# A change to a kernel

A Trainium2 kernel in Tile. Each change is traced through the code before it is run; then its result is given, and at the end why.

## The inputs

From the reference program:

~~~python
D_MODEL = 1024
BATCH = 1
SEQ = 128
DEPTH = 2
DEC_BATCH = 1
DEC_SEQ = 1024
PAST_LEN = 256
GRID_W = 64
N_EVEN = (DEPTH + 1) // 2
N_ODD = DEPTH // 2
DA_HEADS = 4
DA_QK = 64
DA_V = 2 * DA_QK
DA_WIDTH = DA_HEADS * DA_V
S5_WIDTH = D_MODEL - DA_WIDTH
S5_CH = 16
S5_GROUPS = S5_WIDTH // S5_CH
S5_STATE = 64
IN_WIDTH = 3 * DA_WIDTH + S5_WIDTH
POOL_WINDOWS = (2, 4, 8, 16)
POOL_GROUPS = len(POOL_WINDOWS)
POOL_CH = D_MODEL // POOL_GROUPS
FF_HIDDEN = 4 * D_MODEL
N_MOD = 6
ROPE_BASE = 10000.0
Q_BLOCK = 128
EPS = 1e-6
kernel_name = 'hybrid_diffattn_s5_pool_diffusion_step'
~~~

The reference program's inputs, by name, type and shape:

~~~text
x_prompt: float32 [1, 128, 1024]
x_sample: float32 [1, 1024, 1024]
cache_k: float32 [1, 1, 256, 4, 128]
cache_v: float32 [1, 1, 256, 4, 128]
state_s5: float32 [1, 1, 2, 32, 64, 2]
c: float32 [1, 1024]
c_ctx: float32 [1024]
mod_w: float32 [2, 1024, 6144]
mod_b: float32 [2, 6144]
norm_g: float32 [2, 2, 1024]
mix_w_in: float32 [1, 1024, 2048]
mix_w_out: float32 [1, 1024, 1024]
diff_lambda_qk: float32 [1, 4, 64]
diff_subln_g: float32 [1, 128]
s5_lambda_re: float32 [1, 2, 32, 64]
s5_lambda_im: float32 [1, 2, 32, 64]
s5_log_dt: float32 [1, 2, 32]
s5_b_re: float32 [1, 2, 32, 64, 16]
s5_b_im: float32 [1, 2, 32, 64, 16]
s5_c_re: float32 [1, 2, 32, 16, 64]
s5_c_im: float32 [1, 2, 32, 16, 64]
s5_d: float32 [1, 512]
s5_w_glu: float32 [1, 512, 512]
pool_w: float32 [1, 4, 256, 256]
pool_scale: float32 [1, 1024]
ff_w1: float32 [2, 1024, 4096]
ff_w2: float32 [2, 4096, 1024]
final_norm_g: float32 [1024]
~~~

## The kernel

This version passes the check below. Parts that the changes do not touch are left out, as marked.

~~~python
import math
import numpy as np
import concourse.bass as bass
import concourse.tile as tile
from concourse import mybir
from concourse.masks import make_identity
F32 = mybir.dt.float32
F32R = mybir.dt.float32r
I32 = mybir.dt.int32
AF = mybir.ActivationFunctionType
ALU = mybir.AluOpType
AX = mybir.AxisListType
PSUM = bass.MemoryType.PSUM
DRAM = bass.MemoryType.DRAM
D = 1024
KT = 8
TL, TX = 1024, 128
NTOK = TL + TX
NB = 3
BN = 384
HEADS = 4
PAST = 256
KEYS = TL + PAST
G = 32
C8 = 8
NCL, NCX = TL // C8, TX // C8
UC = NCL + 1 + NCX
SLOTS = UC + 1
FF = 4096
NFF = FF // 128
EPS = 1e-6
RB = 3
LAM_INIT = 0.8 - 0.6 * math.exp(-0.3 * 0)
WINDOWS = (2, 4, 8, 16)
MAGIC = 12582912.0
SEGS = [[(0, BN, 0)], [(0, BN, 0)], [(0, 256, 0), (256, BN, 1)]]
def build(nc, tc, a, o, probe=None):
    V, A, T, P = nc.vector, nc.scalar, nc.tensor, nc.gpsimd
    dma = nc.sync.dma_start
    def pr(name, ap):
        if probe is not None:
            probe(nc, name, ap)
    class Pool:
        def __init__(self, name, side=None, space=None, waits="tile"):
            kw = dict(name=name, bufs=1)
            if waits is not None:
                kw["reuse_waits"] = waits
            if space is not None:
                kw["space"] = space
            if side is not None:
                kw["side"] = side
            self.cm = tc.tile_pool(**kw)
            self.p = self.cm.__enter__()
        def __call__(self, shape, dt, name, bufs=1, tag=None):
            return self.p.tile(shape, dt, name=name, tag=tag or name, bufs=bufs)
        def close(self):
            self.cm.__exit__(None, None, None)
    def tt(e, out, x, y, op):
        e.tensor_tensor(out, x, y, op=op)
    def stt(e, out, x, s, y, op0, op1):
        e.scalar_tensor_tensor(out, x, s, y, op0=op0, op1=op1)
    dr = Pool("dram", space=DRAM, waits=None)
    uS = dr([512, C8, UC], F32, "uS")
    yS = dr([G, 128, UC], F32, "yS")
# ... lines 65 to 69 left out
    cS = dr([KT, 128, NTOK], F32, "cS")
    K = Pool("consts", side="left")
    ident = K([128, 128], F32, "ident")
# ... lines 73 to 84 left out
    def part(n, pat=None, **kw):
        v = pack[:, off[0]:off[0] + n]
        off[0] += n
        return v.rearrange(pat, **kw) if pat else v
# ... lines 89 to 95 left out
    dskip = part(4)
# ... lines 97 to 105 left out
    W = Pool("W", side="left")
    WA = [Pool("WA", side="left")]
    WB = [2]
    GB = [3]
    YB = [1]
    H = Pool("H", side="left")
    psn = Pool("psn", side="left", space=PSUM)
    def bcast(ap, shape):
        return ap.to_broadcast(shape)
    def table_set(name):
        return nc.scalar.preload_act_table_set(name)
    table_set("silu_and_others")
    IT = Pool("inT", side="right")
    inT = IT([128, G, 2, 128], F32, "inT")
    S = Pool("s5p", side="right")
# ... lines 121 to 131 left out
        V.tensor_scalar(k, t, 1.4426950408889634, MAGIC, op0=ALU.mult, op1=ALU.add)
# ... lines 133 to 136 left out
        V.tensor_scalar(p, r, cf[7], None, op0=ALU.mult)
        for i in (6, 5, 4, 3, 2, 1):
            stt(V, p, p, cf[i], r, ALU.add, ALU.mult)
        V.tensor_scalar(p, p, 1.0, None, op0=ALU.add)
        V.tensor_scalar(k, k, 127.0 + 8388608.0, None, op0=ALU.add)
        V.tensor_scalar(k.bitcast(I32), k.bitcast(I32), 23, None, op0=ALU.logical_shift_left)
# ... lines 143 to 165 left out
    V.tensor_scalar(kk, kk, MAGIC, None, op0=ALU.add)
# ... lines 167 to 169 left out
    c1 = 6.28125
# ... lines 171 to 181 left out
    tt(V, pw[:, :, 1], trig, mag[:, None, :].to_broadcast([128, 2, G]), ALU.mult)
    def cmul(e, ore, oim, xr, xi, yr, yi, tmp, neg_im=False):
        tt(e, ore, xr, yr, ALU.mult)
        tt(e, tmp, xi, yi, ALU.mult)
        tt(e, ore, ore, tmp, ALU.subtract)
        tt(e, oim, xr, yi, ALU.mult)
        tt(e, tmp, xi, yr, ALU.mult)
        tt(e, oim, oim, tmp, ALU.add)
# ... lines 190 to 212 left out
    tt(V, fden[:, 2], am1, lim, ALU.mult)
    tt(V, ff[:, 1], ff[:, 1], fden[:, 2], ALU.subtract)
    tt(V, ff, ff, fden[:, 0:1].to_broadcast([128, 2, G]), ALU.mult)
    bb = S([128, 2, G + 1, 16], F32, "bb")
    V.memset(bb[:, :, G], 0.0)
    big = S([128, 512], F32, "in_t", bufs=2)
    bgv = big.rearrange("p (g h) -> p g h", g=G)
    fb = lambda j: ff[:, j, :, None].to_broadcast([128, G, 16])
    cmul(V, bb[:, 0, :G], bb[:, 1, :G], fb(0), fb(1), braw[:, 0], braw[:, 1], bgv)
    pin = S([128, 2, C8, G], F32, "pin")
    pout = S([128, 2, C8, G], F32, "pout")
    V.tensor_copy(pin[0:64], pw[0:64, :, 0:8][:, :, ::-1])
    V.tensor_copy(pin[64:128], pw[64:128, :, 0:8])
    V.tensor_copy(pout[0:64], pw[0:64, :, 1:9])
    V.tensor_copy(pout[64:128], pw[64:128, :, 1:9][:, :, ::-1])
    A.activation(csil[:, :, 0:2], cs, AF.Silu)
    V.memset(csil[:, :, 2:32], 0.0)
    def mod_chunk(layer, n):
        gp = lambda shape, nm: psn(shape, F32, nm, bufs=GB[0], tag="g") if psn is not None else pT([128, 512], F32, "tp", bufs=2)
        pm = gp([128, 512], "pm")
        for k2 in range(4):
            raw = W([128, 2, 512], F32, "raw", bufs=RB)
            dma(raw, a["mod_w"][layer, n, k2])
            for j in range(2):
                k = 2 * k2 + j
                g = k % 4
                T.matmul(pm[32 * g:32 * g + 32], csil[:, k], raw[:, j], start=k < 4, stop=k >= 4,
                         tile_position=(0, 32 * g))
        ms = K([128, 512], F32, "ms", bufs=1)
        A.activation(ms, pm, AF.Copy)
        p2 = gp([128, 4, 2], "p2")
        p2 = p2 if psn is not None else p2[:, 0:8].rearrange("p (a b) -> p a b", a=4)
        for j in range(4):
            T.matmul(p2[:, j], ms[:, 128 * j:128 * j + 128], sel2, start=True, stop=True)
        tt(V, modc[layer][:, 4 * n:4 * n + 4], p2, modb[:, layer, 4 * n:4 * n + 4, None].to_broadcast([128, 4, 2]),
           ALU.add)
    def scale_vec(i):
        layer, half = divmod(i, 2)
        s = modc[layer][:, (3 * half + 1) * 8:(3 * half + 2) * 8]
        stt(V, avec[i], s, 1.0, ng[:, i, :, None].to_broadcast([128, KT, 2]), ALU.add, ALU.mult)
    def norm_stats(xb, sc, tag, nb=2):
        ps = psn([128, BN], F32, "nps", bufs=GB[0], tag="g")
        for k in range(KT):
            sq = sc([128, BN], F32, tag[0], bufs=nb)
            A.activation(sq, xb[:, k], AF.Square)
            g = k % 4
            T.matmul(ps[32 * g:32 * g + 32], ones32, sq, start=k < 4, stop=k >= 4, tile_position=(0, 32 * g))
        s4 = sc([128, BN], F32, tag[1], bufs=nb)
        A.activation(s4, ps, AF.Copy)
        pb = psn([128, BN], F32, "npb", bufs=GB[0], tag="g")
        T.matmul(pb, selbc, s4, start=True, stop=True)
        y = sc([128, BN], F32, tag[2], bufs=YB[0])
        A.activation(y, pb, AF.Ln, bias=epsc)
        A.activation(y, y, AF.Exp, scale=-0.5)
        u = sc([128, BN], F32, tag[1], bufs=nb)
        tt(V, u, y, y, ALU.mult)
        stt(V, u, pb, epsc, u, ALU.add, ALU.mult)
        V.tensor_scalar(u, u, -0.5, 1.5, op0=ALU.mult, op1=ALU.add)
        tt(V, y, y, u, ALU.mult)
        return y
    def norm_apply(b, xb, y, i, shift, sc, tag, hi, lo, nb=2):
        for k in range(KT):
            t = sc([128, BN], F32, tag, bufs=nb)
            for s0, s1, r in SEGS[b]:
                stt(V, t[:, s0:s1], xb[:, k, s0:s1], avec[i][:, k, r:r + 1], y[:, s0:s1], ALU.mult, ALU.mult)
                A.activation(hi[:, k, s0:s1], t[:, s0:s1], AF.Identity, bias=shift[:, k, r:r + 1])
                stt(V, lo[:, k, s0:s1], t[:, s0:s1], shift[:, k, r:r + 1], hi[:, k, s0:s1], ALU.add, ALU.subtract)
    def weights(src, shape, scale=None, nm="w"):
        raw = W(shape, F32, "raw", bufs=RB)
        dma(raw, src)
        hi = WA[0](shape, F32R, nm + "h", bufs=WB[0])
        lo = WA[0](shape, F32R, nm + "l", bufs=WB[0])
        if scale is None:
            A.activation(hi, raw, AF.Copy)
            tt(V, lo, raw, hi, ALU.subtract)
        else:
            A.activation(hi, raw, AF.Copy, scale=scale)
            stt(V, lo, raw, scale, hi, ALU.mult, ALU.subtract)
        return hi, lo
    def mm3(p, w, x, nk, order=None):
        n = 0
        for k in order or range(nk):
            for wi, xi in ((0, 0), (0, 1), (1, 0)):
                T.matmul(p, w[wi][:, k], x[xi][:, k], start=n == 0, stop=n == 3 * nk - 1)
                n += 1
    hb, wu = [], []
    shift0 = modc[0][:, 0:8]
    for b in range(NB):
        xb = X0([128, KT, BN], F32, "x0", bufs=2)
        if b == 0:
            mod_chunk(0, 0)
        for k in range(0, KT, 4):
            dma(xb[:, k:k + 4], a["x"][b][:, k:k + 4])
        if b == 0:
            for n in range(1, 4):
                mod_chunk(0, n)
            scale_vec(0)
        if b < 2:
            wu.append(weights(a["w_in"][b], [128, KT, 128]))
        y = norm_stats(xb, X0, ("sq", "sq", "y"), 3)
        hi = H([128, KT, BN], F32R, f"hi{b}")
        lo = H([128, KT, BN], F32R, f"lo{b}")
# ... lines 315 to 317 left out
    def table(e, src, pwr, g0):
        xri = S([128, 2, 4, C8, 16], F32, "in_ri", bufs=2)
        xr, xi = xri[:, 0], xri[:, 1]
        tmp = S([128, 512], F32, "in_t", bufs=2).rearrange("p (g s h) -> p g s h", g=4, s=C8)
        sh = [128, 4, C8, 16]
        q = lambda j: pwr[:, j, :, g0:g0 + 4].rearrange("p s g -> p g s")[:, :, :, None].to_broadcast(sh)
        w = lambda j: src[j][:, g0:g0 + 4, None, :].to_broadcast(sh)
        return xr, xi, tmp, q, w, e
# ... lines 326 to 373 left out
    R = Pool("mix", side="left")
    UM = Pool("um", side="left")
    ST = R([128, 2, G, SLOTS], F32, "ST")
    U = [R([128, 8, UC], F32, f"U{i}") for i in range(4)]
# ... lines 378 to 396 left out
    for g0 in range(0, G, 3):
        n = min(3, G - g0)
        for ri in range(2):
# ... lines 400 to 406 left out
            A.activation(s[64:128, :, NCL + 2:UC + 1], p[64:128, :n, NCL + 1:UC][:, :, ::-1], AF.Copy)
            V.memset(s[64:128, :, NCL + 1:NCL + 2], 0.0)
    pin_.close()
    IT.close()
    RP = Pool("rope", side="right")
    SO = Pool("s5o", side="right")
    cos = RP([128, NTOK], F32, "cos")
    sin = RP([128, NTOK], F32, "sin")
    dma(cos, a["cos"])
    dma(sin, a["sin"])
    rp = lambda shape, dt, name: RP(shape, dt, name, bufs=7, tag="rp")
    def scan_step(j):
        sh = [128, 2, G]
        if j < NCX:
            cur = ST[:, :, :, j:j + NCL + 2:NCL + 1]
            nxt = ST[:, :, :, j + 1:j + NCL + 3:NCL + 1]
            sh = sh + [2]
            ar, ai = ar8[:, :, :, None].to_broadcast(sh), ai8[:, :, :, None].to_broadcast(sh)
        else:
            cur, nxt, ar, ai = ST[:, :, :, j], ST[:, :, :, j + 1], ar8, ai8
        t1 = RP(sh, F32, "sc1", bufs=2)
        t2 = RP(sh, F32, "sc2", bufs=2)
        tt(V, t1, cur, ar, ALU.mult)
        tt(V, t2, cur[:, ::-1], ai, ALU.mult)
        tt(V, t1, t1, t2, ALU.add)
        tt(V, nxt, nxt, t1, ALU.add)
    pvt = Pool("pvt", side="right", space=PSUM)
    py = Pool("py", side="right", space=PSUM)
    def proj_tile(h, kind):
        w = weights(a["w_in"][4 + 3 * h + kind], [128, KT, 128], scale=0.125 if kind == 0 else None)
        for b in range(NB):
            p = pmm([128, BN], F32, "pmm", bufs=4)
            mm3(p, w, hb[b], KT)
            if kind < 2:
                cb, sb = cos[:, b * BN:(b + 1) * BN], sin[:, b * BN:(b + 1) * BN]
                zs = rp([128, BN], F32, "zs")
                A.activation(zs[0:64], p[64:128], AF.Copy)
                A.activation(zs[64:128], p[0:64], AF.Copy)
                t = rp([128, BN], F32, "rt")
                tt(V, t, p, cb, ALU.mult)
                tt(P, zs, zs, sb, ALU.mult)
                tt(P, t, t, zs, ALU.add)
                hi = rp([128, BN], F32R, "rhi")
                lo = rp([128, BN], F32R, "rlo")
                A.activation(hi, t, AF.Copy)
                tt(V, lo, t, hi, ALU.subtract)
                for i, x in enumerate((hi.bitcast(F32), lo.bitcast(F32))):
                    if kind == 0:
                        dma(qS[h, i].rearrange("x m r c -> (x m r) c")[:, b * BN:(b + 1) * BN], x)
                        continue
                    kd = kS[h, i].rearrange("x m r c -> (x m r) c")
                    if b < 2:
                        dma(kd[:, b * BN:(b + 1) * BN], x)
                    else:
                        dma(kd[:, 768:1024], x[:, 0:256])
                        dma(kd[:, KEYS:KEYS + TX], x[:, 256:384])
                if kind == 1 and b == 2:
                    dma(o["nk"][h], t[:, 256:384])
# ... lines 465 to 484 left out
        raw = rp([128, PAST], F32, "craw")
        dma(raw, a[("", "cache_k", "cache_v")[kind]][h])
        hi = rp([128, PAST], F32R, "chi")
        lo = rp([128, PAST], F32R, "clo")
# ... lines 489 to 495 left out
    def s5_out(oc):
        g0 = 4 * oc
        orr = SO([128, 4, 128], F32, "orr", bufs=2)
        oii = SO([128, 4, 128], F32, "oii", bufs=2)
        mt = SO([128, 4, 128], F32, "mt", bufs=2)
        dma(orr, oS[0, g0:g0 + 4].rearrange("g p m -> p g m"))
        dma(oii, oS[1, g0:g0 + 4].rearrange("g p m -> p g m"))
        dma(mt, mS[g0:g0 + 4].rearrange("g s h x -> (s h) g x"))
        yb = SO([128, 4, UC], F32, "yb", bufs=1)
        for g2 in range(2):
            gg = g0 + 2 * g2
            E = SO([128, 2, 2, UC], F32, "E", bufs=2)
            V.tensor_copy(E[0:64], ST[0:64, :, gg:gg + 2, 0:UC])
            A.activation(E[64:128, :, :, 0:NCL], ST[64:128, :, gg:gg + 2, 0:NCL][:, :, :, ::-1], AF.Copy)
            A.activation(E[64:128, :, :, NCL + 1:UC], ST[64:128, :, gg:gg + 2, NCL + 1:UC][:, :, :, ::-1], AF.Copy)
            V.memset(E[64:128, :, :, NCL:NCL + 1], 0.0)
            p = py([128, 2, UC], F32, "py", bufs=2)
            for j in range(2):
                gi = 2 * g2 + j
                g = g0 + gi
                T.matmul(p[:, j], mt[:, gi], U[g // 8][:, g % 8], start=True, stop=False)
                T.matmul(p[:, j], orr[:, gi], E[:, 0, j], start=False, stop=False)
                T.matmul(p[:, j], oii[:, gi], E[:, 1, j], start=False, stop=True)
            A.activation(yb[:, 2 * g2:2 * g2 + 2], p, AF.Copy)
        dma(yS[g0:g0 + 4].rearrange("g p c -> p g c"), yb)
    step = 0
    for i in range(12):
        proj_tile(*divmod(i, 3))
        if i < 8:
            for _ in range(16):
                scan_step(step)
                step += 1
        if i == 7:
            sfin = RP([128, 2, G], F32, "sfin")
            V.tensor_copy(sfin, ST[:, :, :, UC])
            dma(o["ns"], sfin)
        if i >= 8:
            s5_out(2 * (i - 8))
            s5_out(2 * (i - 8) + 1)
    assert step == NCL
    py.close()
    pvt.close()
    pmm.close()
    SO.close()
    RP.close()
    R.close()
    H.close()
    WA[0].close()
    GP = Pool("glu", side="left")
    WA[0] = GP
    AT = Pool("att", side="right")
    pS = Pool("pS", side="left", space=PSUM)
    ofs = {}
    last_exp = [None]
    SP = [pS([128, KEYS], F32, f"SP{m}") for m in range(2)]
    pT = Pool("pT", side="right", space=PSUM)
    work = [(h, qb) for h in range(HEADS) for qb in range(9)]
    hd, st = {}, {}
    def load_head(h):
        Q = [AT([128, NTOK], F32R, f"Q{m}", bufs=2) for m in range(2)]
        Kd = [AT([128, KEYS + TX], F32R, f"Kd{m}", bufs=2) for m in range(2)]
        Kl = AT([128, KEYS + TX], F32R, "Kl", bufs=2)
        Vv = [AT([128, 11, 128], F32R, f"V{m}", bufs=2) for m in range(2)]
        cast = nc.gpsimd.dma_start
        cast(Q[0], qS[h, :, :, 0])
        cast(Q[1][0:64], qS[h, 1, :, 1])
        cast(Q[1][64:128], qS[h, 0, :, 1])
        for m in range(2):
            for half in range(2):
                cast(Kd[m][64 * half:64 * half + 64], kS[h, 0, :, m])
        for m in range(2):
            cast(Kl[64 * m:64 * m + 64], kS[h, 1, :, m])
            cast(Vv[m], vS[h, m])
        l1 = AT([128, 9], F32, "l1", bufs=2)
        hd[h] = (Q, Kd, Kl, Vv, l1)
    def stage_a(i):
        h, qb = work[i]
        Q, Kd, Kl, Vv, l1 = hd[h]
        q0 = 128 * qb
        nm = AT([128, 2], F32, "nm", bufs=2)
        ll = AT([128, 2], F32, "ll", bufs=2)
        ee = []
        for m in range(2):
            if qb < 8:
                cuts, n, k0 = [0, 512, 1024, KEYS], KEYS, 0
            else:
                cuts, n, k0 = [0, TX], TX, KEYS
            pr_ = slice(64 * m, 64 * m + 64)
            for c0, c1 in zip(cuts[:-1], cuts[1:]):
                T.matmul(SP[m][:, c0:c1], Q[m][:, q0:q0 + 128], Kd[m][:, k0 + c0:k0 + c1],
                         start=True, stop=False)
                T.matmul(SP[m][:, c0:c1], Q[m][pr_, q0:q0 + 128], Kl[pr_, k0 + c0:k0 + c1],
                         start=False, stop=True)
            s = SP[m][:, 0:n]
            V.tensor_reduce(nm[:, m:m + 1], s, AX.X, ALU.max, negate=True)
            e = AT([128, KEYS], F32, f"e{m}", bufs=3 - m)
            last_exp[0] = A.activation(e[:, :n], s, AF.Exp, bias=nm[:, m:m + 1], accum_out=ll[:, m:m + 1])
            ee.append(e[:, :n])
        cf = AT([128, 1], F32, "cf", bufs=2)
        V.reciprocal(cf, ll[:, 1:2])
        V.tensor_scalar(cf, cf, ll[:, 0:1], lamn, op0=ALU.mult, op1=ALU.mult)
        V.tensor_copy(l1[:, qb:qb + 1], ll[:, 0:1])
        A.activation(ee[1], ee[1], AF.Identity, scale=cf)
        tt(P, ee[0], ee[0], ee[1], ALU.add)
        st[i] = ee[0]
    wt = {}
    def stage_b(i):
        h, qb = work[i]
        Q, Kd, Kl, Vv, l1 = hd[h]
        w = st.pop(i)
        odd = qb % 2 if qb < 8 else 0
        if odd == 0:
            wt[h] = [AT([128, 10, 256], F32R, f"wt{j}", bufs=1) for j in range(2)]
        wh, wl = wt[h]
        nk = 10 if qb < 8 else 1
        for k0 in range(0, nk, 4):
            n = min(4, nk - k0)
            pt = pT([128, 4, 128], F32, "tp", bufs=2)
            for j in range(n):
                T.transpose(pt[:, j], w[:, 128 * (k0 + j):128 * (k0 + j + 1)], ident)
            c = slice(128 * odd, 128 * odd + 128)
            A.activation(wh[:, k0:k0 + n, c], pt[:, :n], AF.Copy)
            tt(V, wl[:, k0:k0 + n, c], pt[:, :n], wh[:, k0:k0 + n, c], ALU.subtract)
        if odd == 0 and qb < 8:
            return
        N = 256 if qb < 8 else 128
        po = pT([128, 512], F32, "tp", bufs=2)
        n = 0
        for k in range(nk):
            kv = k if qb < 8 else 10
            for vi, wi in ((0, 0), (0, 1), (1, 0)):
                T.matmul(po[:, :N], Vv[vi][:, kv], wt[h][wi][:, k, :N], start=n == 0, stop=n == 3 * nk - 1)
                n += 1
        if h not in ofs:
            ofs[h] = AT([128, NTOK], F32, "of", bufs=1)
        A.activation(ofs[h][:, 128 * (qb - odd):128 * (qb - odd) + N], po[:, :N], AF.Copy)
    def head_norm(h):
        l1, of = hd[h][4], ofs[h]
        pv = pT([128, 512], F32, "tp", bufs=2)
        for b in range(NB):
            sq = AT([128, BN], F32, "osq", bufs=2)
            A.activation(sq, of[:, b * BN:(b + 1) * BN], AF.Square)
            for j in range(3):
                T.matmul(pv[:, 3 * b + j:3 * b + j + 1], sq[:, 128 * j:128 * j + 128], ones32[:, 0:1],
                         start=True, stop=True)
        vv = AT([128, 3, 9], F32, "vv", bufs=2)
        v, y, u = vv[:, 0], vv[:, 1], vv[:, 2]
        stt(V, v, l1, EPS * 128.0, l1, ALU.mult, ALU.mult)
        tt(V, v, v, pv[:, 0:9], ALU.add)
        V.tensor_scalar(v, v, 1.0 / 128.0, None, op0=ALU.mult)
        V.tensor_scalar(y.bitcast(I32), v.bitcast(I32), 1, None, op0=ALU.logical_shift_right)
        V.tensor_scalar(y.bitcast(I32), y.bitcast(I32), -1.0, float(0x5F3759DF), op0=ALU.mult, op1=ALU.add)
        for _ in range(4):
            tt(V, u, y, y, ALU.mult)
            tt(V, u, u, v, ALU.mult)
            V.tensor_scalar(u, u, -0.5, 1.5, op0=ALU.mult, op1=ALU.add)
            tt(V, y, y, u, ALU.mult)
        for b in range(NB):
            pb = pT([128, 512], F32, "tp", bufs=2)
            for j in range(3):
                T.matmul(pb[:, 128 * j:128 * j + 128], y[:, 3 * b + j:3 * b + j + 1].to_broadcast([128, 128]), ident,
                         start=True, stop=True)
            ob = of[:, b * BN:(b + 1) * BN]
            stt(V, ob, ob, sgc, pb[:, :BN], ALU.mult, ALU.mult)
            dma(cS[h][:, b * BN:(b + 1) * BN], ob)
    sgc = AT([128, 1], F32, "sgc")
    V.tensor_scalar(sgc, subg, 1.0 - LAM_INIT, None, op0=ALU.mult)
    ghi = GP([128, 4, NTOK], F32R, "ghi")
    glo = GP([128, 4, NTOK], F32R, "glo")
    def s5_gelu(i):
        for half in range(2):
            ts_ = slice(4 * half, 4 * half + 4)
            uf = GP([128, 4, UC], F32, "uf", bufs=1)
            yf = GP([128, 4, UC], F32, "yf", bufs=1)
            dma(uf, uS[128 * i:128 * i + 128, ts_])
            for g in range(8):
                dma(yf[16 * g:16 * g + 16], yS[8 * i + g].rearrange("(t x) c -> x t c", t=C8)[:, ts_])
            stt(V, yf, uf, dskip[:, i:i + 1], yf, ALU.mult, ALU.add)
            for (u0, u1, c0, c1) in ((0, NCL, 0, TL), (NCL + 1, UC, TL, NTOK)):
                w = u1 - u0
                q = GP([128, 4 * NCL], F32, "gq", bufs=1)[:, 0:4 * w].rearrange("p (s c) -> p s c", s=4)
                g_ = uf.rearrange("p s c -> p (s c)")[:, 0:4 * w].rearrange("p (s c) -> p s c", s=4)
                y_ = yf[:, :, u0:u1]
                A.activation(q, y_, AF.Square)
                P.tensor_scalar(q, q, 0.044715, 1.0, op0=ALU.mult, op1=ALU.add)
                tt(P, q, q, y_, ALU.mult)
                A.activation(q, q, AF.Tanh, scale=math.sqrt(2.0 / math.pi))
                stt(V, g_, q, 1.0, y_, ALU.add, ALU.mult)
                hv = ghi[:, i, c0:c1].rearrange("p (c s) -> p s c", s=C8)[:, ts_]
                lv = glo[:, i, c0:c1].rearrange("p (c s) -> p s c", s=C8)[:, ts_]
                A.activation(hv, g_, AF.Copy, scale=0.5)
                stt(V, lv, g_, 0.5, hv, ALU.mult, ALU.subtract)
    wg = {}
    def s5_glu(i, b):
        if b == 0:
            wg[i] = weights(a["w_glu"][i], [128, 4, 128], nm="g")
        c0 = b * BN
        p = pT([128, 512], F32, "tp", bufs=2)
        mm3(p[:, :BN], wg[i], (ghi[:, :, c0:c0 + BN], glo[:, :, c0:c0 + BN]), 4)
        sg = GP([128, BN], F32, "sg", bufs=1)
        A.activation(sg, p[:, :BN], AF.Tanh, scale=0.5)
        so = GP([128, BN], F32, "so", bufs=1)
        tt(P, so, ghi[:, i, c0:c0 + BN], glo[:, i, c0:c0 + BN], ALU.add)
        P.tensor_scalar(sg, sg, 0.5, 0.5, op0=ALU.mult, op1=ALU.add)
        tt(P, so, so, sg, ALU.mult)
        dma(cS[4 + i][:, c0:c0 + BN], so)
    psn = None
    fill = {}
    for n in range(8):
        fill.setdefault(2 + 2 * n, []).append(lambda n=n: mod_chunk(0, 4 + n))
    for i in range(4):
        fill.setdefault(18 + i, []).append(lambda i=i: s5_gelu(i))
    for n in range(12):
        fill.setdefault(23 + n, []).append(lambda n=n: s5_glu(*divmod(n, 3)))
    load_head(0)
    LAG = 2
    nw = len(work)
    for i in range(nw + LAG):
        if i < nw:
            h, qb = work[i]
            if qb == 3 and h + 1 < HEADS:
                load_head(h + 1)
            stage_a(i)
        if i >= LAG:
            stage_b(i - LAG)
            if work[i - LAG][1] == 8:
                head_norm(work[i - LAG][0])
        for f in fill.get(i, []):
            f()
    scale_vec(1)
    pT.close()
    pS.close()
    AT.close()
    GP.close()
    XP = Pool("xp", side="left")
    BK = Pool("blk", side="left")
    HP = Pool("hid", side="right")
    psn = Pool("ps2", side="left", space=PSUM)
    GB[0] = 2
    YB[0] = 2
    with tc.issue_after(last_exp[0].ins):
        lnexp = table_set("natural_log_exp_and_others")
    tc_ln = tc.issue_after(lnexp.ins)
    tc_ln.__enter__()
    CX = Pool("catx", side="right")
    WA[0] = Pool("WO", side="right")
    WB[0] = 3
    p1 = lambda shape: psn(shape, F32, "p1", bufs=2)
    p2 = lambda shape: psn(shape, F32, "p2", bufs=4)
    hid = lambda shape, dt, nm: HP(shape, dt, nm, bufs=4)
    x = []
    for b in range(NB):
        xb = XP([128, KT, BN], F32, f"x{b}")
        dma(xb, a["x"][b])
        x.append(xb)
    cat = []
    blk = lambda: BK([128, KT, BN], F32R, "blk", bufs=6)
    for b in range(NB):
        if b == 0:
            cat.append((CX([128, KT, BN], F32R, "c0h"), CX([128, KT, BN], F32R, "c0l")))
        else:
            cat.append((blk(), blk()))
    KORD = (4, 5, 6, 7, 0, 1, 2, 3)
    for b in range(NB):
        for k in KORD:
            src = hid([128, BN], F32, ("ph", "pl")[k % 2])
            dma(src, cS[k][:, b * BN:(b + 1) * BN])
            A.activation(cat[b][0][:, k], src, AF.Copy)
            tt(V, cat[b][1][:, k], src, cat[b][0][:, k], ALU.subtract)
    def add_to(b, k, p, gate):
        for s0, s1, r in SEGS[b]:
            stt(V, x[b][:, k, s0:s1], p[:, s0:s1], gate[:, k, r:r + 1], x[b][:, k, s0:s1], ALU.mult, ALU.add)
    def norm_block(i, b):
        shift = modc[i // 2][:, 24 * (i % 2):24 * (i % 2) + 8]
        y = norm_stats(x[b], HP, ("r", "s", "y"))
        hi, lo = blk(), blk()
        norm_apply(b, x[b], y, i, shift, HP, "r", hi, lo)
        return hi, lo
    h1 = []
    wo = {}
    order = [(d, b) for d in range(5) for b in range(NB)] + [(d, b) for b in range(NB) for d in range(5, KT)]
    for d, b in order:
        if d not in wo:
            wo[d] = weights(a["w_out"][d], [128, KT, 128])
        p = p2([128, BN])
        mm3(p, wo[d], cat[b], KT, KORD)
        add_to(b, d, p, modc[0][:, 16:24])
        if d == KT - 1:
            h1.append(norm_block(1, b))
    WA[0].close()
    CX.close()
    WA[0] = Pool("W1", side="right")
    W2 = Pool("W2", side="right")
    def mlp(layer, h, after, extra=None):
        gate = modc[layer][:, 40:48]
        prev = None
        def second(w2, b, hd_):
            for d in range(KT):
                p = p2([128, BN])
                n = 0
                for j in range(2):
                    for wi, hi_ in ((0, 0), (0, 1), (1, 0)):
                        T.matmul(p, w2[j][wi][:, d], hd_[j][hi_], start=n == 0, stop=n == 5)
                        n += 1
                add_to(b, d, p, gate)
        for c in range(NFF // 2):
            w1 = [weights(a["w1"][layer, 2 * c + j], [128, KT, 128]) for j in range(2)]
            w2 = []
            for j in range(2):
                raw = W([128, KT, 128], F32, "raw", bufs=RB)
                dma(raw, a["w2"][layer, 2 * c + j].rearrange("p (k m) -> p k m", k=KT))
                hi = W2([128, KT, 128], F32R, "w2h", bufs=3)
                lo = W2([128, KT, 128], F32R, "w2l", bufs=3)
                A.activation(hi, raw, AF.Copy)
                tt(V, lo, raw, hi, ALU.subtract)
                w2.append((hi, lo))
            for b in range(NB):
                hh = []
                for j in range(2):
                    p = p1([128, BN])
                    mm3(p, w1[j], h[b], KT)
                    r = HP([128, BN], F32, "r", bufs=2)
                    A.activation(r, p, AF.Relu)
                    ph = hid([128, BN], F32R, "ph")
                    A.activation(ph, r, AF.Square)
                    s = HP([128, BN], F32, "s", bufs=2)
                    tt(V, s, r, r, ALU.mult)
                    pl = hid([128, BN], F32R, "pl")
                    tt(V, pl, s, ph, ALU.subtract)
                    hh.append((ph, pl))
                if prev is not None:
                    second(*prev)
                    if c == NFF // 2 - 1 and b > 0:
                        after(b - 1)
                prev = (w2, b, hh)
            if extra is not None:
                extra(c)
        second(*prev)
        after(NB - 1)
    hs = []
    def after_mlp0(b):
        if b == 0:
            scale_vec(2)
            scale_vec(3)
            tt(V, gps, modc[1][:, 16:24], pscale[:, :, None].to_broadcast([128, KT, 2]), ALU.mult)
        hs.append(norm_block(2, b))
# ... lines 842 to 846 left out
    for i in range(10):
        s0 = 112 * i if i < 9 else TL
        c0, c1 = (8 if 0 < i < 9 else 0), (120 if i < 8 else 128)
# ... lines 850 to 859 left out
        for gp in range(2):
# ... lines 861 to 872 left out
        for hf in range(2):
            p = p2([128, 4, 128])
            for d in range(4):
                g = 2 * hf + d // 2
                T.matmul(p[:, d, c0:c1], ys[g][:, 128 * (d % 2):128 * (d % 2) + 128], band[:, g, c0:c1],
                         start=True, stop=True)
            for d in range(4):
                dd = 4 * hf + d
                t0 = s0 + c0
                while t0 < s0 + c1:
                    b_ = t0 // BN
                    t1 = min(s0 + c1, (b_ + 1) * BN)
                    xs = x[b_][:, dd, t0 - b_ * BN:t1 - b_ * BN]
                    r = int(i == 9)
                    stt(V, xs, p[:, d, t0 - s0:t1 - s0], gps[:, dd, r:r + 1], xs, ALU.mult, ALU.add)
                    t0 = t1
        if i in (3, 6, 9):
            h2.append(norm_block(3, len(h2)))
    def final(b):
        y = norm_stats(x[b], HP, ("r", "s", "y"))
        for k in range(KT):
            ot = hid([128, BN], F32, ("ph", "pl")[k % 2])
            stt(V, ot, x[b][:, k], ng[:, 4, k:k + 1], y, ALU.mult, ALU.mult)
            dma(o["y"][b][:, k], ot)
    mlp(1, h2, final)
    tc_ln.__exit__(None, None, None)
    W2.close()
    WA[0].close()
    HP.close()
    psn.close()
    BK.close()
    XP.close()
    W.close()
    K.close()
    dr.close()
def rope_perm():
    p = np.zeros(128, np.int64)
    for m in range(2):
        for half in range(2):
            for r in range(16):
                i = m * 32 + half * 16 + r
                p[i] = m * 64 + half * 32 + r
                p[i + 64] = m * 64 + half * 32 + r + 16
    return p
def rope_tables():
    half = 32
    inv = (1.0 / (10000.0 ** (np.arange(0, half, 2, dtype=np.float32) / np.float32(half)))).astype(np.float32)
    t = np.arange(TL)
    pos = [(t // 64).astype(np.float32), (t % 64).astype(np.float32)]
    cos = np.ones((128, NTOK), np.float32)
    sin = np.zeros((128, NTOK), np.float32)
    for m in range(2):
        for hf in range(2):
            for r in range(16):
                i = m * 32 + hf * 16 + r
                ang = (pos[hf] * inv[r]).astype(np.float32)
                c, s = np.cos(ang).astype(np.float32), np.sin(ang).astype(np.float32)
                cos[i, :TL] = cos[i + 64, :TL] = c
                sin[i, :TL] = -s
                sin[i + 64, :TL] = s
    return cos, sin
def band_table():
    e = np.zeros((128, 4, 128), np.float32)
    for g, w in enumerate(WINDOWS):
        for t in range(128):
            lo, hi = max(t - w // 2, 0), min(t + w // 2, 128)
            e[lo:hi, g, t] = np.float32(1.0) / np.float32(hi - lo)
            e[t, g, t] -= np.float32(1.0)
    return e
# ... lines 942 to 970 left out
    tiles = [win[:, 1536 + 128 * i:1536 + 128 * i + 128] for i in range(4)]
# ... lines 972 to 976 left out
    a["w_in"] = c(np.stack([sta(w) for w in tiles]))
    wo = inp["mix_w_out"][0]
    a["w_out"] = c(np.stack([sta(wo[:, 128 * d:128 * d + 128]) for d in range(KT)]))
    wg = inp["s5_w_glu"][0]
# ... lines 981 to 990 left out
OUTS = {"y": (NB, 128, KT, BN), "nk": (HEADS, 128, TX), "nv": (HEADS, 128, TX), "ns": (128, 2, G)}
def results(r):
    c = np.ascontiguousarray
    tok = r["y"].transpose(0, 3, 2, 1).reshape(NTOK, D)
    perm = rope_perm()
    nk = np.empty_like(r["nk"])
    nk[:, perm] = r["nk"]
    return (c(tok[TL:][None]), c(tok[:TL][None]), c(nk.transpose(2, 0, 1)[None, None]),
            c(r["nv"].transpose(2, 0, 1)[None, None]),
            c(r["ns"].reshape(2, 64, 2, G).transpose(0, 3, 1, 2)[None, None]))
def kernel(**inputs):
# ... lines 1002 to 1006 left out
    a = {n: nc.dram_tensor(f"in_{n}_dram", v.shape, mybir.dt.from_np(v.dtype), kind="ExternalInput").ap()
         for n, v in arrays.items()}
    o = {n: nc.dram_tensor(f"out_{n}_dram", s, F32, kind="ExternalOutput").ap() for n, s in OUTS.items()}
# ... lines 1010 to 1014 left out
~~~

## The check

Each version is built for the chip and then run in the instruction-level simulator with its race detector on. The run must end, and the outputs must be finite and agree with the reference within bounds. A version can fail by a data race, a semaphore race, a deadlock, NaN or inf, wrong values, a read of memory that it has not written, or a refusal by the build. The simulator fills memory that was never written with NaN and refuses most reads of bytes that still belong to an earlier tile. Tile gives a tile its slot at its first write; tiles of one tag take their slots in the order in which the code first writes them, while other ready work may be reordered; a deadlock over slots is found when the kernel is built.

## Change 1, to the kernel above

~~~diff
--- before.py
+++ after.py
@@ -228,7 +228,7 @@
     A.activation(csil[:, :, 0:2], cs, AF.Silu)
     V.memset(csil[:, :, 2:32], 0.0)
     def mod_chunk(layer, n):
-        gp = lambda shape, nm: psn(shape, F32, nm, bufs=GB[0], tag="g") if psn is not None else pT([128, 512], F32, "tp", bufs=2)
+        gp = lambda shape, nm: psn(shape, F32, nm, bufs=GB[0], tag="g")
         pm = gp([128, 512], "pm")
         for k2 in range(4):
             raw = W([128, 2, 512], F32, "raw", bufs=RB)
@@ -241,7 +241,6 @@
         ms = K([128, 512], F32, "ms", bufs=1)
         A.activation(ms, pm, AF.Copy)
         p2 = gp([128, 4, 2], "p2")
-        p2 = p2 if psn is not None else p2[:, 0:8].rearrange("p (a b) -> p a b", a=4)
         for j in range(4):
             T.matmul(p2[:, j], ms[:, 128 * j:128 * j + 128], sel2, start=True, stop=True)
         tt(V, modc[layer][:, 4 * n:4 * n + 4], p2, modb[:, layer, 4 * n:4 * n + 4, None].to_broadcast([128, 4, 2]),
@@ -280,8 +279,9 @@
     def weights(src, shape, scale=None, nm="w"):
         raw = W(shape, F32, "raw", bufs=RB)
         dma(raw, src)
-        hi = WA[0](shape, F32R, nm + "h", bufs=WB[0])
-        lo = WA[0](shape, F32R, nm + "l", bufs=WB[0])
+        nb = WB[0] if nm == "w" else 1
+        hi = WA[0](shape, F32R, nm + "h", bufs=nb)
+        lo = WA[0](shape, F32R, nm + "l", bufs=nb)
         if scale is None:
             A.activation(hi, raw, AF.Copy)
             tt(V, lo, raw, hi, ALU.subtract)
@@ -431,9 +431,14 @@
         tt(V, t1, t1, t2, ALU.add)
         tt(V, nxt, nxt, t1, ALU.add)
     pvt = Pool("pvt", side="right", space=PSUM)
-    py = Pool("py", side="right", space=PSUM)
+    psn = Pool("psm", side="right", space=PSUM)
+    GB[0] = 2
+    wq = {}
+    def proj_weights(i):
+        if i < 12:
+            wq[i] = weights(a["w_in"][4 + i], [128, KT, 128], scale=0.125 if i % 3 == 0 else None)
     def proj_tile(h, kind):
-        w = weights(a["w_in"][4 + 3 * h + kind], [128, KT, 128], scale=0.125 if kind == 0 else None)
+        w = wq.pop(3 * h + kind)
         for b in range(NB):
             p = pmm([128, BN], F32, "pmm", bufs=4)
             mm3(p, w, hb[b], KT)
@@ -519,9 +524,15 @@
             A.activation(yb[:, 2 * g2:2 * g2 + 2], p, AF.Copy)
         dma(yS[g0:g0 + 4].rearrange("g p c -> p g c"), yb)
     step = 0
+    proj_weights(0)
     for i in range(12):
+        if i == 8:
+            psn.close()
+            py = Pool("py", side="right", space=PSUM)
         proj_tile(*divmod(i, 3))
+        proj_weights(i + 1)
         if i < 8:
+            mod_chunk(0, 4 + i)
             for _ in range(16):
                 scan_step(step)
                 step += 1
@@ -533,6 +544,7 @@
             s5_out(2 * (i - 8))
             s5_out(2 * (i - 8) + 1)
     assert step == NCL
+    scale_vec(1)
     py.close()
     pvt.close()
     pmm.close()
@@ -541,8 +553,8 @@
     R.close()
     H.close()
     WA[0].close()
-    GP = Pool("glu", side="left")
-    WA[0] = GP
+    BA = Pool("blkA", side="left")
+    ga = [BA([128, KT, BN], F32R, "blk", bufs=3) for _ in range(NB)]
     AT = Pool("att", side="right")
     pS = Pool("pS", side="left", space=PSUM)
     ofs = {}
@@ -660,53 +672,26 @@
             dma(cS[h][:, b * BN:(b + 1) * BN], ob)
     sgc = AT([128, 1], F32, "sgc")
     V.tensor_scalar(sgc, subg, 1.0 - LAM_INIT, None, op0=ALU.mult)
-    ghi = GP([128, 4, NTOK], F32R, "ghi")
-    glo = GP([128, 4, NTOK], F32R, "glo")
     def s5_gelu(i):
-        for half in range(2):
-            ts_ = slice(4 * half, 4 * half + 4)
-            uf = GP([128, 4, UC], F32, "uf", bufs=1)
-            yf = GP([128, 4, UC], F32, "yf", bufs=1)
-            dma(uf, uS[128 * i:128 * i + 128, ts_])
-            for g in range(8):
-                dma(yf[16 * g:16 * g + 16], yS[8 * i + g].rearrange("(t x) c -> x t c", t=C8)[:, ts_])
-            stt(V, yf, uf, dskip[:, i:i + 1], yf, ALU.mult, ALU.add)
-            for (u0, u1, c0, c1) in ((0, NCL, 0, TL), (NCL + 1, UC, TL, NTOK)):
-                w = u1 - u0
-                q = GP([128, 4 * NCL], F32, "gq", bufs=1)[:, 0:4 * w].rearrange("p (s c) -> p s c", s=4)
-                g_ = uf.rearrange("p s c -> p (s c)")[:, 0:4 * w].rearrange("p (s c) -> p s c", s=4)
-                y_ = yf[:, :, u0:u1]
-                A.activation(q, y_, AF.Square)
-                P.tensor_scalar(q, q, 0.044715, 1.0, op0=ALU.mult, op1=ALU.add)
-                tt(P, q, q, y_, ALU.mult)
-                A.activation(q, q, AF.Tanh, scale=math.sqrt(2.0 / math.pi))
-                stt(V, g_, q, 1.0, y_, ALU.add, ALU.mult)
-                hv = ghi[:, i, c0:c1].rearrange("p (c s) -> p s c", s=C8)[:, ts_]
-                lv = glo[:, i, c0:c1].rearrange("p (c s) -> p s c", s=C8)[:, ts_]
-                A.activation(hv, g_, AF.Copy, scale=0.5)
-                stt(V, lv, g_, 0.5, hv, ALU.mult, ALU.subtract)
-    wg = {}
-    def s5_glu(i, b):
-        if b == 0:
-            wg[i] = weights(a["w_glu"][i], [128, 4, 128], nm="g")
-        c0 = b * BN
-        p = pT([128, 512], F32, "tp", bufs=2)
-        mm3(p[:, :BN], wg[i], (ghi[:, :, c0:c0 + BN], glo[:, :, c0:c0 + BN]), 4)
-        sg = GP([128, BN], F32, "sg", bufs=1)
-        A.activation(sg, p[:, :BN], AF.Tanh, scale=0.5)
-        so = GP([128, BN], F32, "so", bufs=1)
-        tt(P, so, ghi[:, i, c0:c0 + BN], glo[:, i, c0:c0 + BN], ALU.add)
-        P.tensor_scalar(sg, sg, 0.5, 0.5, op0=ALU.mult, op1=ALU.add)
-        tt(P, so, so, sg, ALU.mult)
-        dma(cS[4 + i][:, c0:c0 + BN], so)
-    psn = None
-    fill = {}
-    for n in range(8):
-        fill.setdefault(2 + 2 * n, []).append(lambda n=n: mod_chunk(0, 4 + n))
-    for i in range(4):
-        fill.setdefault(18 + i, []).append(lambda i=i: s5_gelu(i))
-    for n in range(12):
-        fill.setdefault(23 + n, []).append(lambda n=n: s5_glu(*divmod(n, 3)))
+        uf = AT([128, C8, UC], F32, "uf")
+        yf = AT([128, C8, UC], F32, "yf")
+        q = AT([128, C8, UC], F32, "gq")
+        dma(uf, uS[128 * i:128 * i + 128])
+        for g in range(8):
+            dma(yf[16 * g:16 * g + 16], yS[8 * i + g].rearrange("(t x) c -> x t c", t=C8))
+        stt(V, yf, uf, dskip[:, i:i + 1], yf, ALU.mult, ALU.add)
+        A.activation(q, yf, AF.Square)
+        P.tensor_scalar(q, q, 0.044715, 1.0, op0=ALU.mult, op1=ALU.add)
+        tt(P, q, q, yf, ALU.mult)
+        A.activation(q, q, AF.Tanh, scale=math.sqrt(2.0 / math.pi))
+        stt(V, uf, q, 1.0, yf, ALU.add, ALU.mult)
+        for u0, u1, b, c0 in ((0, 48, 0, 0), (48, 96, 1, 0), (96, 128, 2, 0), (NCL + 1, UC, 2, 256)):
+            c1 = c0 + 8 * (u1 - u0)
+            hv = ga[b][:, i, c0:c1].rearrange("p (c s) -> p s c", s=C8)
+            lv = ga[b][:, 4 + i, c0:c1].rearrange("p (c s) -> p s c", s=C8)
+            A.activation(hv, uf[:, :, u0:u1], AF.Copy, scale=0.5)
+            stt(V, lv, uf[:, :, u0:u1], 0.5, hv, ALU.mult, ALU.subtract)
+    fill = {5 + 6 * i: [lambda i=i: s5_gelu(i)] for i in range(4)}
     load_head(0)
     LAG = 2
     nw = len(work)
@@ -722,13 +707,11 @@
                 head_norm(work[i - LAG][0])
         for f in fill.get(i, []):
             f()
-    scale_vec(1)
     pT.close()
     pS.close()
     AT.close()
-    GP.close()
     XP = Pool("xp", side="left")
-    BK = Pool("blk", side="left")
+    BB = Pool("blkB", side="left")
     HP = Pool("hid", side="right")
     psn = Pool("ps2", side="left", space=PSUM)
     GB[0] = 2
@@ -739,7 +722,7 @@
     tc_ln.__enter__()
     CX = Pool("catx", side="right")
     WA[0] = Pool("WO", side="right")
-    WB[0] = 3
+    WB[0] = 2
     p1 = lambda shape: psn(shape, F32, "p1", bufs=2)
     p2 = lambda shape: psn(shape, F32, "p2", bufs=4)
     hid = lambda shape, dt, nm: HP(shape, dt, nm, bufs=4)
@@ -749,15 +732,23 @@
         dma(xb, a["x"][b])
         x.append(xb)
     cat = []
-    blk = lambda: BK([128, KT, BN], F32R, "blk", bufs=6)
+    blk2 = lambda: (BA([128, KT, BN], F32R, "blk", bufs=3), BB([128, KT, BN], F32R, "blk", bufs=3))
+    KORD = (4, 5, 6, 7, 0, 1, 2, 3)
+    wgl = [weights(a["w_glu"][i], [128, 4, 128], nm=f"g{i}") for i in range(4)]
     for b in range(NB):
-        if b == 0:
-            cat.append((CX([128, KT, BN], F32R, "c0h"), CX([128, KT, BN], F32R, "c0l")))
-        else:
-            cat.append((blk(), blk()))
-    KORD = (4, 5, 6, 7, 0, 1, 2, 3)
-    for b in range(NB):
-        for k in KORD:
+        cat.append((CX([128, KT, BN], F32R, "c0h"), CX([128, KT, BN], F32R, "c0l")) if b == 0 else blk2())
+        for i in range(4):
+            p = p1([128, BN])
+            mm3(p, wgl[i], (ga[b][:, 0:4], ga[b][:, 4:8]), 4)
+            sg = HP([128, BN], F32, "r", bufs=2)
+            A.activation(sg, p, AF.Tanh, scale=0.5)
+            so = HP([128, BN], F32, "s", bufs=2)
+            tt(V, so, ga[b][:, i], ga[b][:, 4 + i], ALU.add)
+            V.tensor_scalar(sg, sg, 0.5, 0.5, op0=ALU.mult, op1=ALU.add)
+            tt(V, so, so, sg, ALU.mult)
+            A.activation(cat[b][0][:, 4 + i], so, AF.Copy)
+            tt(V, cat[b][1][:, 4 + i], so, cat[b][0][:, 4 + i], ALU.subtract)
+        for k in KORD[4:]:
             src = hid([128, BN], F32, ("ph", "pl")[k % 2])
             dma(src, cS[k][:, b * BN:(b + 1) * BN])
             A.activation(cat[b][0][:, k], src, AF.Copy)
@@ -768,7 +759,7 @@
     def norm_block(i, b):
         shift = modc[i // 2][:, 24 * (i % 2):24 * (i % 2) + 8]
         y = norm_stats(x[b], HP, ("r", "s", "y"))
-        hi, lo = blk(), blk()
+        hi, lo = blk2()
         norm_apply(b, x[b], y, i, shift, HP, "r", hi, lo)
         return hi, lo
     h1 = []
@@ -785,6 +776,7 @@
     WA[0].close()
     CX.close()
     WA[0] = Pool("W1", side="right")
+    WB[0] = 3
     W2 = Pool("W2", side="right")
     def mlp(layer, h, after, extra=None):
         gate = modc[layer][:, 40:48]
@@ -900,8 +892,9 @@
     WA[0].close()
     HP.close()
     psn.close()
-    BK.close()
+    BB.close()
     XP.close()
+    BA.close()
     W.close()
     K.close()
     dr.close()
~~~

### Trace

1. The diff, hunk by hunk.
 - `mod_chunk`: the `pT` fallback goes, so `psn` must be an open pool, tag "g".
 - `weights`: `nb` is `WB[0]` for nm "w", otherwise 1.
 - Projection: `psn = Pool("psm")` on the right in PSUM takes the place of `py`. `GB[0] = 2`. `wq` and `proj_weights` load one tile ahead.
 - Projection loop: `mod_chunk(0, 4 + i)` for i < 8. At i = 8 `psn` closes and `py` opens. `scale_vec(1)` follows the loop.
 - `GP` goes. `BA` holds three `ga` tiles, tag "blk".
 - `s5_gelu` is rewritten in `AT`; `s5_glu` and the mod fills are removed.
 - Output phase: `BB`, `WB[0] = 2`, `wgl`, GLU inline into `cat`, `blk2`, `WB[0] = 3` before the MLP, and new closes.
 - Lines partly left out (part of `proj_tile`, the constants, the layouts) are not guessed at.

2. Modulation chunks. Is any chunk missing or late? Chunks 0..3 run in the norm phase. Trip i = 0 makes chunk 4, i = 3 makes 7, i = 7 makes 11. Twelve chunks of 4 fill the 48 columns of `modc[0]`. `scale_vec(1)` reads columns 32..39, which are chunks 8 and 9, made at i = 4 and 5. `gate = modc[0][:, 16:24]` is chunks 4 and 5. `avec[1]` is written before `norm_block(1, 0)`. Every read has its writer.

3. PSUM in projection. `pmm` has 4 bufs, one bank each. `py` had 2 bufs of 2*145*4 = 1160 bytes, so 2 banks. "g" with `GB[0]` = 2 takes 2 banks for `pm` and `p2`. The new pool occupies as many banks as `py` did, and the two never coexist: `psn.close()` precedes `py = Pool(...)` at i = 8. `s5_out` first uses `py` at i = 8, after that assignment, and reads it as a closure variable. The right PSUM stack is pvt then psm, so the close is from the top. `p2` is now always [128, 4, 2], so `p2[:, j]` is [128, 2].

4. Accumulation flags in `pm`. Could the starts clear each other? k = 0..3 start in quadrants 0..3, and k = 4..7 add in the same quadrants. The Trainium skill's PSUM page gives the zero region as bank by written quadrants, so a start in quadrant 1 leaves quadrant 0's bits alone. `p2`'s four writes each start and stop on separate columns, so nothing accumulates across them.

5. Weight lookahead. "wh" and "wl" have 2 bufs. `proj_weights(0)` precedes trip 0, which pops `wq[0]`; then `proj_weights(1)` is written. After trip 1, `proj_weights(2)` needs the slot of weight 0, whose last matmul was in trip 0. Trip 11 calls `proj_weights(12)`, which does nothing. The index 4 + i equals 4 + 3*h + kind, and i % 3 == 0 is kind 0, so scale 0.125 stays with q. "raw" rotates over 3 slots: each `raw` is consumed by its own casts or matmuls before a later one needs that slot. No cycle forms.

6. Scan interleave. `mod_chunk` touches `raw`, `ms`, "g" and `modc`; `scan_step` touches `ST` and `RP`. No tile is shared.

7. `s5_gelu` shapes. uf, yf and q are [128, 8, 145]. yf gets `yS[8*i+g]` as 16 x 8 x 145 for g = 0..7, which covers 128 partitions. The chunk cuts are 0..48, 48..96 and 96..128, and 129..145 at c0 = 256. The widths are 384, 384, 256 and 128, so all 384 columns of each `ga[b]` are written. For i = 0..3, hi goes to rows 0..3 and lo to rows 4..7, so every row is written too. The layout (c s) gives token 8c + s, as in the removed code.

8. The gap column 128. Does squaring it bring in unwritten data? The removed code also loaded all of `UC` for uf and yf and ran the first `stt` over it, so its bytes were read already. `s5_out` writes `yb` for every column from `p` over all of `UC`, with `E`'s gap set by `V.memset(E[64:128, :, :, NCL:NCL + 1], 0.0)`. The writer of `uS` is left out, but `U` over all 145 columns feeds a matmul. New here is only Square to the last `stt` on a column that none of the four cuts copies out. A finite gap stays harmless.

9. Gelu order. q is Square, P scale, P multiply by yf, Tanh, then `stt` overwrites uf, whose old value was last read by the first `stt`. These are dependencies through tiles, which the framework orders. The bufs=1 tags recycle at i = 5, 11, 17 and 23. The last gelu at 23 is well before `AT.close()`.

10. The "blk" rotation in `BA`, 3 slots. First writes go in the order ga0, ga1, ga2, cat1h, cat2h, h1_0, h1_1, h1_2. cat1h takes ga0's slot; ga0 is last read in GLU trip b = 0, and cat1h is first written in b = 1. cat2h takes ga1's, last read in b = 1. h1_0 takes ga2's, last read in b = 2. h1_1 needs cat1h released: its last `mm3` is (7, 1), just before `norm_block(1, 1)`. h1_2 likewise follows (7, 2). In `BB` cat1l, cat2l and h1_0l fill three slots, then the same turns follow. In the last MLP trip `after(0)` comes at b = 1, after `h[0]`'s last read. No deadlock.

11. GLU operands. `wgl[i]` is [128, 4, 128], with rhs `ga[b][:, 0:4]` and `[:, 4:8]`, nk = 4. Output row 4 + i of `cat[b]` replaces the route through `cS[4 + i]`. `KORD[4:]` is 0..3, which `head_norm` writes, so no read of unwritten `cS` remains. Names g0..g3 have their own tags with one buf, so all four weights stay live. The "r", "s" and p1 tags have 2 bufs and are consumed within each i. VectorE takes two SBUF inputs starting at partition 0.

12. Tanh after `table_set("natural_log_exp_and_others")`. Is a wrong table active? The Trainium skill's ScalarE page lists that set for exp and ln and warns that a missing function yields wrong values silently, but says a back-end pass loads before every activation that needs one. The passing start preloads the silu set and still runs Ln and Exp in `norm_stats`, so loads are not limited to the preloads. Extra loads cost time only.

13. PSUM in the output phase: p1 2, p2 4, "g" 2 banks, 8 in all, as before.

14. SBUF in attention. Removed `GP`: 36864 + 4640 + 2048 + 8192 + 3072 = 54816. Added: `BA` 36864 plus 3*4640 = 13920, so 50784. It shrinks.

15. SBUF in the output phase. W 12288, BA 36864, XP 36864, BB 36864, HP's printed tiles 12288 + 6144 + 3072 = 21504, CX 24576, WO 4*4096 + 8*2048 = 32768. These sum to 201728, which is 8192 above the old form. Against about 208 KiB, at most about 11,100 remain for `K`. `K` is partly left out. Known parts (ident 512, ms 2048, csil 1024, modc 768, modb 384, selbc 512 and small ones) come to about 6 KiB; `pack` is not fully visible. The passing projection phase totals about 199856 without `K`, so `K` is at most about 13136. The fit is probable and not proved. The MLP returns to its old sums with `WB[0] = 3`.

16. Closing order on the left: K, W, BA, XP, BB opened; BB, XP, BA, W, K closed. This is a proper stack. `WA[0]` (the first) closes before `BA` opens.

17. Weighing. No race, slot cycle or missing writer was found. The riskiest new access is `cat[1]` hi landing in `ga[0]`'s slot; it closes because `mm3(p, wgl[i], (ga[b][:, 0:4], ga[b][:, 4:8]), 4)` and the `tt` on `ga[b]` for b = 0 all precede b = 1's first `cat` write. The remaining doubt is the space of step 15, a refusal by the build. The forecast is a pass.

Verdict before the run: it passes the check (chance of passing: 77 in 100).

### Result

The version deadlocked.

~~~text
DeadlockException: Deadlock detected!
Tile wh_7852 (needed by I-7854, InstActivation from kernel.py::286) is waiting for a slot of tag 'wh' (without tag= or offset=, a tile's tag is its name) of pool 'WO' (bufs=2); all of that tag's slots are held by wh_7788, wh_7820.
Tile raw_8298 (needed by I-8299, InstDMACopy from kernel.py::798) is waiting for a slot of tag 'raw' (without tag= or offset=, a tile's tag is its name) of pool 'W' (bufs=3); all of that tag's slots are held by raw_7850, raw_8286, raw_8292.
If the tiles on a line above must be live at the same time, raise bufs= for their tag or give some of them another tag.
  line 1003, in kernel: with tile.TileContext(nc) as tc:
~~~

## Trying a fix

The first line concerns `WO`, tag `wh`, bufs=2: wh_7852 waits while wh_7788 and wh_7820 hold both slots. `order` finishes `d` = 0..4 over all blocks, then walks `range(5, KT)` inside each block. `wo[5]`, `wo[6]` and `wo[7]` are all written at `b` = 0 and read again at `b` = 1 and 2, so three weights must live together. Weight 7 waits for weight 5, whose later reads come after weight 7's. `WB[0] = 2` set it off. The `raw` line follows: raw_7850 belongs to the stuck load and with raw_8286 and raw_8292 holds all of `W`'s three slots, so raw_8298 gets none. With two slots, a repair in `order` must leave at most two weights in the block-major tail. Restoring three buffers adds 8192 bytes to step 15's 201728, leaving at most 3072 for `K`, too little for its printed tiles.

~~~diff
--- before.py
+++ after.py
@@ -765,5 +765,5 @@
     h1 = []
     wo = {}
-    order = [(d, b) for d in range(5) for b in range(NB)] + [(d, b) for b in range(NB) for d in range(5, KT)]
+    order = [(d, b) for d in range(6) for b in range(NB)] + [(d, b) for b in range(NB) for d in range(6, KT)]
     for d, b in order:
         if d not in wo:
~~~

Weight 5 now ends at (5, 2), so its slot is free for weight 7, and only weights 6 and 7 stay live over the tail. All 24 pairs still occur once, and (7, b) still comes last for its block, so `norm_block(1, b)` sees a finished block and the `blk` turns hold. No byte is added. The remaining risk is the space of step 15, with `K` partly left out, or a fault that the deadlock hid; both look small. Chance of passing: 85 in 100.

The patched version passed the check.

The run confirms that two "wh" slots carry the reordered loop and that `K` fits; the patched version was not run on a chip. The patch cures the fault. At `norm_block(1, 0)` four pairs of `order` now remain instead of six. "too little for its printed tiles" is not shown by that count: the printed allocations `ident` and `ms` total 2560 bytes, under 3072. The printed uses of `csil` and `modc` point to 1024 and 768 bytes more, which would pass 3072 if both are fp32 tiles of `K`, but their allocations are left out and three buffers were not tried.

## Why change 1 failed

Tiles of one tag are first written in code order, so a tag needs as many slots as tiles are live at once in code order, unless a read that frees one can run ahead of the write that waits for the slot. The `p2` tiles of the later blocks are first written after that of (7, 0), so the reads that would free a weight cannot overtake it. The rule comes from the stated slot behaviour and the message. Before the change, `WB[0] = 3` protected these lines.

On a chip. The build stops while the instructions are being ordered, so no program exists and nothing reaches a chip.

The trace in hindsight. Step 15 is where it went wrong. It took WO as "4*4096 + 8*2048", a space count at two buffers, and assumed that two were enough. The reduction of `WB[0]` was never tested for how many `wo` tiles live together.

Step 10 quoted (7, 1) and (7, 2) from the same `order` for the "blk" tag and ended "No deadlock" without asking about "wh" and "wl". Step 5 ran the slot rotation only for the projection phase. Step 17's "No race, slot cycle or missing writer was found" rests on that gap, and a slot cycle was there.

The recounted sums 54816 and 50784 hold, and 201728 holds for the printed tiles. The figure of 199856 for the projection phase has no addends in the trace. Step 15's remaining doubt, space, was not what the build reported, and the patched version, which adds no bytes, passed.

To carry over. When a change lowers `bufs` for a tag, write out the loop that uses it. At each tile's first write, count the tiles of its tag, itself included, that are already written in code order and still to be read, and ask whether a read that would free one can run ahead of the write that waits for the slot. A space sum at the lower count does not show that the count is enough.
